# A change to a kernel

A Trainium2 kernel in Tile for eight cores. Each change is traced through the code before it is run; then its result is given, and at the end why.

## The inputs

From the reference program:

~~~python
D_MODEL = 2048
BATCH = 1
SEQ = 128
DEPTH = 1
DEC_BATCH = 1
DEC_SEQ = 256
PAST_LEN = 128
GRID_W = 64
HEAD_DIM = 128
D_MIX = D_MODEL
D_ATTN = D_MIX // 2
D_CONV = D_MIX - D_ATTN
N_HEADS = D_ATTN // HEAD_DIM
N_KV_HEADS = 2
GQA_GROUP = N_HEADS // N_KV_HEADS
D_KV = N_KV_HEADS * HEAD_DIM
CONV_WIDTH = 3
N_EXPERTS = 16
EC_CAPACITY_FACTOR = 2
D_FF_EXPERT = D_MODEL // 2
Q_BLOCK = 128
ROPE_THETA = 10000.0
RMS_EPS = 1e-6
D_IN_PROJ = D_ATTN + 2 * D_KV + 3 * D_CONV
N_MOD = 6
kernel_name = "hybrid_attn_shortconv_ec_moe_dit_step"
_drawn_inputs = setup_float32
def setup_float32(seed: int = 0) -> dict:
    key = jax.random.key(0)
    ks = jax.random.split(key, 24)
    f32 = jnp.float32
    nrm = lambda k, shape, s: jax.random.normal(k, shape, f32) * s
    d_in_s = D_MODEL ** -0.5
    return {
        "x_prompt": nrm(ks[0], (BATCH, SEQ, D_MODEL), 1.0),
        "x_sample": nrm(ks[1], (DEC_BATCH, DEC_SEQ, D_MODEL), 1.0),
        "cache_k": nrm(ks[2], (DEC_BATCH, DEPTH, PAST_LEN, N_KV_HEADS, HEAD_DIM), 1.0),
        "cache_v": nrm(ks[3], (DEC_BATCH, DEPTH, PAST_LEN, N_KV_HEADS, HEAD_DIM), 1.0),
        "c": nrm(ks[4], (DEC_BATCH, D_MODEL), 1.0),
        "c_ctx": nrm(ks[5], (D_MODEL,), 1.0),
        "w_ada": nrm(ks[6], (DEPTH, D_MODEL, N_MOD * D_MODEL), 0.5 * d_in_s),
        "b_ada": nrm(ks[7], (DEPTH, N_MOD * D_MODEL), 0.02),
        "g_norm1": 1.0 + nrm(ks[8], (DEPTH, D_MODEL), 0.02),
        "w_in": nrm(ks[9], (DEPTH, D_MODEL, D_IN_PROJ), d_in_s),
        "g_q": 1.0 + nrm(ks[10], (DEPTH, HEAD_DIM), 0.02),
        "g_k": 1.0 + nrm(ks[11], (DEPTH, HEAD_DIM), 0.02),
        "conv_w": nrm(ks[12], (DEPTH, CONV_WIDTH, D_CONV), CONV_WIDTH ** -0.5),
        "g_attn_out": 1.0 + nrm(ks[13], (DEPTH, D_ATTN), 0.02),
        "g_conv_out": 1.0 + nrm(ks[14], (DEPTH, D_CONV), 0.02),
        "w_out": nrm(ks[15], (DEPTH, D_MIX, D_MODEL), D_MIX ** -0.5),
        "g_norm2": 1.0 + nrm(ks[16], (DEPTH, D_MODEL), 0.02),
        "w_router": nrm(ks[17], (DEPTH, D_MODEL, N_EXPERTS), d_in_s),
        "w_gate": nrm(ks[18], (DEPTH, N_EXPERTS, D_MODEL, D_FF_EXPERT), d_in_s),
        "w_up": nrm(ks[19], (DEPTH, N_EXPERTS, D_MODEL, D_FF_EXPERT), d_in_s),
        "w_down": nrm(ks[20], (DEPTH, N_EXPERTS, D_FF_EXPERT, D_MODEL), D_FF_EXPERT ** -0.5),
    }
def setup_float32(seed=0):
    import zlib
    import numpy as np
    out = dict(_drawn_inputs(seed))
    spreads = {}
    factors = {'g_norm1': 2.997, 'g_q': 8.0, 'g_attn_out': 8.0, 'g_conv_out': 8.0, 'g_norm2': 8.0}
    for name, (base, spread) in spreads.items():
        noise = np.random.default_rng([zlib.crc32(name.encode()), seed]).standard_normal(out[name].shape)
        drawn = base * np.exp(spread * noise) if base else spread * noise
        out[name] = __import__('jax').numpy.asarray(drawn.astype(out[name].dtype))
    for name, factor in factors.items():
        out[name] = (out[name] * factor).astype(out[name].dtype)
    return out
def setup_inputs():
    return {k: jnp.asarray(v).astype(jnp.bfloat16) for k, v in setup_float32(0).items()}
~~~

## The kernel

This version passes the check below. Parts that the changes do not touch are left out, as marked.

~~~python
import numpy as np
import ml_dtypes
from contextlib import ExitStack
from concourse import mybir
import concourse.bass as bass
BF = mybir.dt.bfloat16
F32 = mybir.dt.float32
F16 = mybir.dt.float16
ALU = mybir.AluOpType
ACTF = mybir.ActivationFunctionType
AX = mybir.AxisListType
ALL = ("core_a", "core_b", "hbm")
GROUPS = [list(range(8))]
EPS = 1e-6
def input_shard_spec():
    return {
        "g_norm2": (None, ALL),
        "w_out": (None, None, ALL),
        "w_router": (None, ALL, None),
        "w_gate": (None, ALL, None, None),
        "w_up": (None, ALL, None, None),
        "w_down": (None, ALL, None, None),
    }
def _tables():
    bf = np.zeros((128, 128 + 32), np.float32)
    bf[:, 0:128] = np.eye(128)
    bf[:, 128:160] = np.arange(1, 33)[None, :]
    cs = np.zeros((128, 2, 256), np.float32)
# ... lines 29 to 33 left out
        cs[d, 0] = np.cos(ang)
        cs[d, 1] = np.sin(ang)
# ... lines 36 to 51 left out
def kernel(tc, ins, outs):
    nc = tc.nc
    V, S, G, T, D = nc.vector, nc.scalar, nc.gpsimd, nc.tensor, nc.sync
# ... lines 55 to 58 left out
    SYNC = mybir.DependencyInfo(mybir.DependencyClass.Sync, mybir.DependencyReason.DATA)
    with ExitStack() as es:
        P1 = es.enter_context(tc.sbuf_pool(name="p1", bufs=1))
        W = es.enter_context(tc.sbuf_pool(name="w", bufs=14))
        B12 = es.enter_context(tc.sbuf_pool(name="b12", bufs=2))
        PS = es.enter_context(tc.psum_pool(name="ps", bufs=2))
        def big(name):
            return PS.tile([128, 1024], F32, name=name, tag="big", bufs=2)
        def sm(name, shape=None, dt=F32):
            return PS.tile(shape or [128, 512], dt, name=name, tag="sm", bufs=4)
        def f3(name, shape=None, dt=F32):
            return P1.tile(shape or [128, 2, 384], dt, name=name, tag="f3", bufs=7)
        def k1(name, shape, dt=F32):
            return P1.tile(shape, dt, name=name, tag="k1", bufs=6)
        def o15(name, shape=None, dt=F32):
            return P1.tile(shape or [128, 384], dt, name=name, tag="o15", bufs=8)
        bulk = []
        DEPTH = 4
        def bulk_dma(out, in_):
            i = D.dma_start(out=out, in_=in_)
            if len(bulk) >= DEPTH:
                tc.add_manual_dep(i.ins, bulk[-DEPTH].ins.name, SYNC, reason="pace")
            bulk.append(i)
            return i
# ... lines 83 to 85 left out
        rows = P1.tile([128, 128], BF, name="rows")
        V.memset(rows[64:128, :], 0.0)
        tb = P1.tile([128, 160], BF, name="tb")
# ... lines 89 to 91 left out
        x_sb = B12.tile([128, 3, 2048], BF, name="x_sb", tag="b12")
# ... lines 93 to 100 left out
        G.dma_start(out=rows[32:48, :], in_=ins["g_norm1"].rearrange("o (k p) -> (o k) p", p=128))
        G.dma_start(out=rows[60:62, :], in_=ins["g_norm2"].rearrange("o (b p) -> (o b) p", p=128))
# ... lines 103 to 115 left out
        G.dma_start(out=rows[72:73, :], in_=ins["g_q"][:, :])
        G.dma_start(out=rows[73:74, :], in_=ins["g_k"][:, :])
        role = P1.tile([128, 8], F32, name="role")
        G.dma_start(out=role[:], in_=rl_d[bass.ds(pidg, 1), :, :].rearrange("o p f -> (o p) f"))
        fc = f3("fc", [128, 640])
        G.dma_start(out=fc[:], in_=fc_d[:])
        ck = P1.tile([128, 2, 128], BF, name="ck")
        G.dma_start(out=ck[:], in_=ins["cache_k"][0, 0])
        cv = P1.tile([128, 2, 128], BF, name="cv")
        G.dma_start(out=cv[:], in_=ins["cache_v"][0, 0])
        wr = P1.tile([128, 2, 16], BF, name="wr")
        G.dma_start(out=wr[:], in_=ins["w_router"][0].rearrange("(b p) e -> p b e", p=128))
        ident = tb[:, 0:128]
        iot = tb[:, 128:160]
        cs = fc[:, 0:512].rearrange("p (a b) -> p a b", a=2)
        rotT = fc[:, 512:640]
        wav = ins["w_ada"][0].rearrange("(k p) c -> p k c", p=128)
        def load_cols(src, off, name):
            t = W.tile([128, 16, 256], BF, name=name, tag="w")
            for h in range(4):
                bulk_dma(t[:, 4 * h : 4 * h + 4, :], src[:, 4 * h : 4 * h + 4, bass.ds(off, 256)])
            return t
# ... lines 138 to 158 left out
        wo = W.tile([128, 16, 256], BF, name="wo", tag="w")
# ... lines 160 to 164 left out
        for e in range(2):
            for nm, dst, src in (("g", wg, ins["w_gate"]), ("u", wu, ins["w_up"])):
                v = src[0, e].rearrange("(k p) f -> p k f", p=128)
                for c in range(4):
                    t = W.tile([128, 4, 1024], BF, name=f"w{nm}{e}{c}", tag="w")
# ... lines 170 to 173 left out
            for c in range(4):
                t = W.tile([128, 2, 2048], BF, name=f"wd{e}{c}", tag="w")
# ... lines 176 to 181 left out
        ones = P1.tile([128, 128], BF, name="ones")
        V.memset(ones[:], 1.0)
        onesf = P1.tile([128, 256], F32, name="onesf")
        V.memset(onesf[:], 1.0)
        epsc = P1.tile([128, 1], F32, name="epsc")
        V.memset(epsc[:], EPS)
        SC = 128 ** -0.5
        lsc = P1.tile([128, 1], F32, name="lsc")
        V.memset(lsc[:], float(np.log(SC)))
        ident16 = P1.tile([128, 128], F16, name="ident16")
        V.tensor_copy(ident16[:], ident)
        identf = P1.tile([128, 128], F32, name="identf")
        V.tensor_copy(identf[:], ident)
        affp = P1.tile([128, 2, 64], F32, name="affp")
        V.memset(affp[:], -1.0)
        hx = []
        for e in range(2):
            h_ = P1.tile([128, 8, 64], BF, name=f"hx{e}")
            V.memset(h_[:], 0.0)
            hx.append(h_)
        ss2 = P1.tile([128, 36], F32, name="ss2")
        V.memset(ss2[:], 0.0)
        def rstd_of(out, in_, n, bias=0.0):
            S.activation(out, in_, ACTF.Ln, bias=epsc[:], scale=1.0 / n)
            S.activation(out, out, ACTF.Exp, scale=-0.5, bias=bias)
        ctp = sm("ctp", [128, 128], BF)
        T.transpose(ctp[:, 0:32], rows[0:32, :], ident[0:32, 0:32])
        cnd = P1.tile([128, 2, 16], F32, name="cnd")
        cndf = cnd[:].rearrange("p a b -> p (a b)")
        V.tensor_copy(cndf, ctp[:, 0:32])
        sg = P1.tile([128, 32], F32, name="sg")
# ... lines 213 to 215 left out
        silT = P1.tile([128, 16, 2], F16, name="silT")
        V.tensor_mul(silT[:].rearrange("p k c -> p c k"), cnd[:], sg[:].rearrange("p (c k) -> p c k", c=2))
        rtp = sm("rtp", [128, 128], BF)
        T.transpose(rtp[:], rows[:, :], ident)
        cols = P1.tile([128, 128], F32, name="cols")
        V.tensor_copy(cols[:], rtp[:])
        g1n = cols[:, 32:48]
        bcol = cols[:, 48:60].rearrange("p (b j) -> p j b", b=2)
        g2n = cols[:, 60:62]
        gat = cols[:, 62:64]
        gcv = cols[:, 64:66]
        cwc = cols[:, 66:72].rearrange("p (b w) -> p w b", b=2)
        gqc = cols[:, 72:73]
        gkc = cols[:, 73:74]
        def mod_cols(js, name):
            ps = sm(name + "_ps")
            n = 0
            m = len(js)
            for j in js:
                for b in range(2):
                    for k in range(16):
                        T.matmul(
                            ps[:, n : n + 2],
                            lhsT=wa[j][:, k, b * 128 : b * 128 + 128],
                            rhs=silT[:, k, :],
                            start=(k == 0),
                            stop=(k == 15),
                        )
                    n += 2
            sb = P1.tile([128, m, 2, 2], F32, name=name)
            V.tensor_tensor(
                sb[:],
                ps[:, 0 : 4 * m].rearrange("p (m b c) -> p m b c", b=2, c=2),
                bcol[:, js[0] : js[0] + m, :].unsqueeze(3).to_broadcast([128, m, 2, 2]),
                ALU.add,
            )
            return sb
        ss1 = P1.tile([128, 3], F32, name="ss1")
        r1 = P1.tile([128, 3], F32, name="r1")
        xT = B12.tile([128, 16, 384], F16, name="xT", tag="b12")
        for t in range(3):
            junk = P1.tile([128, 2048], BF, name="xjunk", tag="ys")
            if t == 1:
                V.scalar_tensor_tensor(
                    junk[:], x_sb[:, t, :], 1.0, x_sb[:, t, :], ALU.mult, ALU.mult, accum_out=ss1[:, t : t + 1]
                )
            else:
                S.activation(junk[:], x_sb[:, t, :], ACTF.Square, accum_out=ss1[:, t : t + 1])
            rstd_of(r1[:, t : t + 1], ss1[:, t : t + 1], 2048)
            rd = P1.tile([128, 128], F16, name="rd", tag="rd", bufs=2)
            V.tensor_scalar_mul(rd[:], identf[:], r1[:, t : t + 1])
            for h in range(4):
# ... lines 268 to 278 left out
                if h % 2 == 0:
                    V.tensor_copy(o, tp[:].rearrange("p (k n) -> p k n", k=4))
                else:
                    S.copy(o, tp[:].rearrange("p (k n) -> p k n", k=4))
        mod1 = mod_cols((0, 1), "mod1")
        mods = P1.tile([128, 8, 8], F32, name="mods")
        with tc.collective(replica_groups=GROUPS, shared_outs=[mods[:]], sems=1, stream="e1") as cc:
            inc = cc.remote_dma_broadcast_einops(
                mods[:], mod1[:].rearrange("p m b c -> p (m b c)"), remote_sem=cc.sems[0], repeat="R p f -> S p R f"
            )
            cc.wait_inc(cc.sems[0], inc, acquire=[mods[:]])
        modv = mods[:].rearrange("p r (m b c) -> p r m b c", m=2, b=2)
        A1 = P1.tile([128, 8, 2, 2], F32, name="A1")
# ... lines 292 to 300 left out
        hT = B12.tile([128, 16, 384], F16, name="hT", tag="b12")
# ... lines 302 to 310 left out
                    (V if e == "V" else G).tensor_scalar(hT[:, k, sl], xT[:, k, sl], sc_, sh_, ALU.mult, ALU.add)
                n += 1
        m0, m1 = role[:, 2:3], role[:, 3:4]
        def proj_start():
            ps = big("pj")
            return ps[:].rearrange("p (b n) -> p b n", b=2)
        def proj_blk(pv, s, b):
            for k in range(16):
                T.matmul(
                    pv[:, b, 0:384],
                    lhsT=wi[s][:, k, b * 128 : b * 128 + 128],
                    rhs=hT[:, k, :],
                    start=(k == 0),
                    stop=(k == 15),
                )
        def norm_rope(src, sqin, gcol, f, nm, bias):
            sq = o15(nm + "sq", [128, 384], BF)
            S.activation(sq[:], sqin, ACTF.Square)
            ssp = sm("ssp")
            T.matmul(ssp[:, 0:384], lhsT=ones[:], rhs=sq[:], start=True, stop=True)
            rp = sm("rp")
            T.matmul(rp[:, 0:256], lhsT=rotT, rhs=src[:, 128:384], start=True, stop=True)
            rs = o15(nm + "rs")
            rstd_of(rs[:], ssp[:, 0:384], 128, bias)
            rt = o15(nm + "rt", [128, 256])
            V.tensor_tensor(rt[:], rp[:, 0:256], cs[:, 1], ALU.mult)
            G.tensor_tensor(src[:, 128:384], src[:, 128:384], cs[:, 0], ALU.mult)
            V.tensor_tensor(src[:, 128:384], src[:, 128:384], rt[:], ALU.add)
            V.tensor_tensor(f, src[:], rs[:], ALU.mult)
        pk = proj_start()
        proj_blk(pk, 1, 0)
        proj_blk(pk, 1, 1)
        kraw = f3("kraw")
        S.copy(kraw[:], pk[:, :, 0:384])
        kr = o15("kr")
        V.tensor_scalar_mul(kr[:], pk[:, 0, 0:384], m0)
        V.scalar_tensor_tensor(kr[:], pk[:, 1, 0:384], m1, kr[:], ALU.mult, ALU.add)
        ku = o15("ku")
        G.tensor_scalar_mul(ku[:], kr[:], gkc)
        pq = proj_start()
        proj_blk(pq, 0, 0)
        kf = P1.tile([128, 384], F16, name="kf")
        norm_rope(ku, kr[:], gkc, kf[:], "k", 0.0)
        qraw = f3("qraw")
        qu, qf = [], o15("qf", [128, 2, 384], F16)
        def q_blk(b):
            u = o15(f"qu{b}")
            V.tensor_scalar_mul(u[:], pq[:, b, 0:384], gqc)
            S.activation(qraw[:, b, :], pq[:, b, 0:384], ACTF.Copy, scale=role[:, 1:2])
            return u
        proj_blk(pq, 0, 1)
        u0 = q_blk(0)
        pv_ = proj_start()
        norm_rope(u0, pq[:, 0, 0:384], gqc, qf[:, 0, :], "q0", lsc[:])
        proj_blk(pv_, 2, 0)
        u1 = q_blk(1)
        norm_rope(u1, pq[:, 1, 0:384], gqc, qf[:, 1, :], "q1", lsc[:])
        vraw = f3("vraw")
        vb = o15("vb", [128, 2, 384], BF)
        S.copy(vb[:, 0, :], pv_[:, 0, 0:384])
        proj_blk(pv_, 2, 1)
        S.copy(vb[:, 1, :], pv_[:, 1, 0:384])
        V.tensor_copy(vraw[:], pv_[:, :, 0:384])
        def pick(out, a, b_, shape, nm):
            tmp = P1.tile(shape, F32, name=nm, tag="pk", bufs=2)
            V.tensor_scalar_mul(tmp[:], a, m0)
            V.scalar_tensor_tensor(out, b_, m1, tmp[:], ALU.mult, ALU.add)
        vsel = P1.tile([128, 4, 128], BF, name="vsel")
        pick(vsel[:, 3, :], cv[:, 0, :], cv[:, 1, :], [128, 128], "vtmp2")
        kcs = P1.tile([128, 128], BF, name="kcs")
# ... lines 381 to 383 left out
        kc = P1.tile([128, 128], BF, name="kc")
        V.tensor_copy(kc[:], kcp[:])
        mx = P1.tile([128, 6], F32, name="mx")
        sme = P1.tile([128, 6], F32, name="sme")
        pes, ptt = {}, {}
        units = [(h, t) for h in range(2) for t in (1, 2, 0)]
        for h, t in units:
            n = 128 if t == 0 else 384
            sp = sm("sp")
            if t == 0:
# ... lines 394 to 403 left out
            V.tensor_scalar_mul(pe[:, 0:n], pe[:, 0:n], sme[:, i : i + 1])
            pes[h, t] = pe
        vp = sm("vp", [128, 2, 3, 128], BF)
        for b in range(2):
            for t in range(3):
                T.transpose(vp[:, b, t, :], vb[:, b, t * 128 : t * 128 + 128], ident)
        vt3 = o15("vt3", [128, 3, 128])
        V.tensor_scalar_mul(vt3[:], vp[:, 0], m0)
        V.scalar_tensor_tensor(vsel[:, 0:3, :], vp[:, 1], m1, vt3[:], ALU.mult, ALU.add)
        vout = P1.tile([128, 2, 128], BF, name="vout")
        V.tensor_copy(vout[:], vp[:, :, 0, :])
        tp_ = f3("tpad", [128, 2, 392])
        G.memset(tp_[:], 0.0)
        G.tensor_mul(tp_[:, :, 1:129], kraw[:, :, 0:128], vraw[:, :, 0:128])
        G.tensor_mul(tp_[:, :, 131:387], kraw[:, :, 128:384], vraw[:, :, 128:384])
        cacc = f3("cacc", [128, 2, 388])
        ctm = f3("ctm", [128, 2, 388])
        conv = f3("conv")
        for b in range(2):
            G.tensor_scalar_mul(cacc[:, b, 0:386], tp_[:, b, 0:386], cwc[:, 0, b : b + 1])
            for w in (1, 2):
                G.tensor_scalar_mul(ctm[:, b, 0:386], tp_[:, b, w : w + 386], cwc[:, w, b : b + 1])
                G.tensor_tensor(cacc[:, b, 0:386], cacc[:, b, 0:386], ctm[:, b, 0:386], ALU.add)
            G.tensor_mul(conv[:, b, 0:128], cacc[:, b, 0:128], qraw[:, b, 0:128])
            G.tensor_mul(conv[:, b, 128:384], cacc[:, b, 130:386], qraw[:, b, 128:384])
        gsel = P1.tile([128, 2], F32, name="gsel")
        V.tensor_scalar_mul(gsel[:], gat, role[:, 0:1])
        V.scalar_tensor_tensor(gsel[:], gcv, role[:, 1:2], gsel[:], ALU.mult, ALU.add)
        mraw = f3("mraw")
        mixs = o15("mixs", [128, 2, 384], BF)
        msq = o15("msq", [128, 2, 384], BF)
        mixa = B12.tile([128, 2, 8, 384], BF, name="mixa", tag="b12")
        for h in range(2):
            pts = P1.tile([128, 4, 256], F16, name=f"pt{h}", tag="pt", bufs=2)
# ... lines 438 to 454 left out
            with tc.collective(replica_groups=GROUPS, shared_outs=[mixa[:, h]], sems=1, stream=f"e2{h}") as cc:
                inc = cc.remote_dma_broadcast_einops(
                    mixa[:, h], mixs[:, h, :], remote_sem=cc.sems[0], repeat="R p f -> S p R f"
                )
                cc.wait_inc(cc.sems[0], inc, acquire=[mixa[:, h]])
        sqp = o15("sqp", [128, 2, 128], BF)
        S.activation(sqp[:], kraw[:, :, 0:128], ACTF.Square)
        spp = sm("spp")
        T.matmul(spp[:, 0:256], lhsT=ones[:], rhs=sqp[:].rearrange("p b n -> p (b n)"), start=True, stop=True)
# ... lines 464 to 471 left out
        kout = P1.tile([128, 2, 128], BF, name="kout")
        V.tensor_copy(kout[:].rearrange("p b n -> p (b n)"), kp[:, 0:256])
        D.dma_start(out=outs[2][0, 0], in_=kout[:])
        D.dma_start(out=outs[3][0, 0], in_=vout[:])
        mod2 = mod_cols((3, 4), "mod2")
        g1c = mod_cols((2,), "g1c")
        g2c = mod_cols((5,), "g2c")
        Gc = P1.tile([128, 2, 2], F32, name="Gc")
        V.scalar_tensor_tensor(
            Gc[:], mod2[:, 1], 1.0, g2n.unsqueeze(2).to_broadcast([128, 2, 2]), ALU.add, ALU.mult
        )
        wrf = P1.tile([128, 2, 16], F32, name="wrf")
        G.tensor_copy(wrf[:], wr[:])
        wrG = P1.tile([128, 2, 2, 16], F32, name="wrG")
        for b in range(2):
            for c in range(2):
                G.tensor_scalar_mul(wrG[:, b, c, :], wrf[:, b, :], Gc[:, b, c : c + 1])
        shb = f3("shb", [128, 2, 2, 128])
        G.tensor_copy(
            shb[:].rearrange("p b c n -> p (b c) n"),
            mod2[:, 0].rearrange("p b c -> p (b c)").unsqueeze(2).to_broadcast([128, 4, 128]),
        )
        sq_ps = sm("ssq")
        for c in range(2):
            for b in range(2):
                T.matmul(
                    sq_ps[:, 4 + c * 16 : 20 + c * 16],
                    lhsT=shb[:, b, c, :],
                    rhs=wrf[:, b, :],
                    start=(b == 0),
                    stop=(b == 1),
                )
        for t in range(3):
            for b in range(2):
                T.matmul(
                    sq_ps[:, t : t + 1],
                    lhsT=msq[:, b, t * 128 : t * 128 + 128],
                    rhs=ones[:, 0:1],
                    start=(b == 0),
                    stop=(b == 1),
                )
        V.tensor_copy(ss2[:, 0:3], sq_ps[:, 0:3])
        V.tensor_copy(ss2[:, 4:36], sq_ps[:, 4:36])
        ssa = P1.tile([128, 8, 36], F32, name="ssa")
        with tc.collective(replica_groups=GROUPS, shared_outs=[ssa[:]], sems=1, stream="e2s") as cc:
            inc = cc.remote_dma_broadcast_einops(ssa[:], ss2[:], remote_sem=cc.sems[0], repeat="R p f -> S p R f")
            cc.wait_inc(cc.sems[0], inc, acquire=[ssa[:]])
        xop = sm("xop", [128, 2, 3, 128], BF)
        for b in range(2):
            for t in range(3):
# ... lines 522 to 524 left out
        sa = P1.tile([128, 2, 3], F32, name="sa")
# ... lines 526 to 528 left out
        ra = P1.tile([128, 2, 3], F32, name="ra")
        rstd_of(ra[:], sa[:], 1024)
        rg = [f3("rg0"), f3("rg1")]
        for g in range(2):
            rb = sm("rb")
            for t in range(3):
                dg = P1.tile([128, 128], F32, name="dg", tag="pk", bufs=2)
                V.tensor_scalar_mul(dg[:], identf[:], ra[:, g, t : t + 1])
                T.matmul(rb[:, t * 128 : t * 128 + 128], lhsT=onesf[:, 0:128], rhs=dg[:], start=True, stop=True)
            for b in range(2):
                for c, sl in ((0, slice(0, 128)), (1, slice(128, 384))):
                    S.activation(rg[g][:, b, sl], rb[:, sl], ACTF.Copy, scale=g1c[:, 0, b, c : c + 1])
        pw = [big("pw0"), big("pw1")]
        for h in range(2):
            for b in range(2):
                for r in range(8):
                    g = r // 4
                    T.matmul(
                        pw[b][:, g * 512 : g * 512 + 384],
                        lhsT=wo[:, 2 * r + h, b * 128 : b * 128 + 128],
                        rhs=mixa[:, h, r, :],
                        start=(h == 0 and r % 4 == 0),
                        stop=(h == 1 and r % 4 == 3),
                    )
        x1T = f3("x1T")
        sqx = f3("sqx")
        for b in range(2):
            ta = o15(f"ta{b}")
            tc_ = o15(f"tc{b}")
            V.tensor_tensor(ta[:], pw[b][:, 0:384], rg[0][:, b, :], ALU.mult)
            G.tensor_tensor(ta[:], ta[:], xoT[:, b, :], ALU.add)
            V.tensor_tensor(tc_[:], pw[b][:, 512:896], rg[1][:, b, :], ALU.mult)
            V.tensor_tensor(x1T[:, b, :], ta[:], tc_[:], ALU.add)
            S.activation(sqx[:, b, :], x1T[:, b, :], ACTF.Square)
        oh = B12.tile([128, 3, 16, 64], F16, name="oh", tag="b12")
        G.memset(oh[:], 0.0)
        lg = sm("lg")
        for t in range(3):
            c = 0 if t == 0 else 1
            for b in range(2):
                T.matmul(
                    lg[:, t * 17 : t * 17 + 16],
                    lhsT=x1T[:, b, t * 128 : t * 128 + 128],
                    rhs=wrG[:, b, c, :],
                    start=(b == 0),
                    stop=(b == 1),
                )
        for t in range(3):
            for b in range(2):
                T.matmul(
                    lg[:, t * 17 + 16 : t * 17 + 17],
                    lhsT=sqx[:, b, t * 128 : t * 128 + 128],
                    rhs=onesf[:, 0:1],
                    start=(b == 0),
                    stop=(b == 1),
                )
        s3 = P1.tile([128, 51], F32, name="s3")
        V.tensor_copy(s3[:], lg[:, 0:51])
        r3 = o15("r3", [128, 8, 51])
        with tc.collective(replica_groups=GROUPS, shared_outs=[r3[:]], sems=1, stream="e3") as cc:
            inc = cc.remote_dma_broadcast_einops(r3[:], s3[:], remote_sem=cc.sems[0], repeat="R p f -> S p R f")
            cc.wait_inc(cc.sems[0], inc, acquire=[r3[:]])
        x1 = P1.tile([128, 3, 256], F32, name="x1")
        for t in range(3):
            xp1 = sm("x1p")
            for b in range(2):
                T.transpose(xp1[:, b * 128 : b * 128 + 128], x1T[:, b, t * 128 : t * 128 + 128], identf[:])
            S.copy(x1[:, t, :], xp1[:, 0:256])
        shs = P1.tile([128, 32], F32, name="shs")
        V.tensor_reduce(shs[:], ssa[:, :, 4:36].rearrange("p r f -> p f r"), AX.X, ALU.add)
        l3 = P1.tile([128, 51], F32, name="l3")
        V.tensor_reduce(l3[:], r3[:].rearrange("p r f -> p f r"), AX.X, ALU.add)
        l3v = l3[:].rearrange("p (t f) -> p t f", t=3)
        r2 = P1.tile([128, 3], F32, name="r2")
        rstd_of(r2[:], l3v[:, :, 16], 2048)
        x1n = o15("x1n", [128, 3, 256], F16)
        aff = P1.tile([128, 3, 16], F32, name="aff")
        for t in range(3):
# ... lines 607 to 610 left out
            G.tensor_scalar_mul(x1n[:, t, :], x1[:, t, :], r2[:, t : t + 1])
        am = P1.tile([128, 3], F32, name="am")
# ... lines 613 to 628 left out
        m8 = P1.tile([64, 4, 8], F32, name="m8")
        V.max(out=m8[:, 0, :], in_=aps[0:64, 0:256])
        V.match_replace(out=wk[0][:], in_to_replace=m8[:, 0, :], in_values=aps[0:64, 0:256], imm_value=-2.0)
        V.max(out=m8[:, 1, :], in_=wk[0][:])
        V.match_replace(out=wk[1][:], in_to_replace=m8[:, 1, :], in_values=wk[0][:], imm_value=-2.0)
# ... lines 634 to 646 left out
        rk = P1.tile([128, 3, 16], BF, name="rk")
# ... lines 648 to 683 left out
        with tc.collective(replica_groups=GROUPS, shared_outs=[xr[:]], sems=1, stream="e5") as cc:
# ... lines 685 to 689 left out
            )
            cc.wait_inc(cc.sems[0], inc, acquire=[xr[:]])
        affv = [affp[:, 0, 0:16], affp[:, 0, 32:48], affp[:, 1, 32:48]]
        st = B12.tile([128, 8, 384], F16, name="st", tag="b12")
        for t in range(3):
            G.tensor_tensor(oh[:, t], oh[:, t], affv[t].unsqueeze(2).to_broadcast([128, 16, 64]), ALU.mult)
            tp = sm("stp", [128, 8, 128], F16)
            for r in range(8):
                T.transpose(tp[:, r, :], oh[:, t, 2 * r : 2 * r + 2, :].rearrange("p e s -> p (e s)"), ident16[:])
            S.copy(st[:, :, t * 128 : t * 128 + 128], tp[:])
        g2b = P1.tile([128, 2, 256], F32, name="g2b", tag="pt", bufs=2)
        gps = sm("gps")
        for c in range(2):
            for b in range(2):
                dg = P1.tile([128, 128], F32, name="dg2", tag="pk", bufs=2)
                V.tensor_scalar_mul(dg[:], identf[:], g2c[:, 0, b, c : c + 1])
                T.matmul(
                    gps[:, c * 256 + b * 128 : c * 256 + b * 128 + 128],
                    lhsT=onesf[:, 0:128],
                    rhs=dg[:],
                    start=True,
                    stop=True,
                )
        S.copy(g2b[:].rearrange("p c n -> p (c n)"), gps[:])
        ys = P1.tile([128, 2048], BF, name="ys", tag="ys")
        for e in range(2):
# ... lines 716 to 755 left out
            V.tensor_copy(ys[sl, 0:1024], yp[0][sl, :])
            S.copy(ys[sl, 1024:2048], yp[1][sl, :])
        yr = W.tile([128, 8, 256], BF, name="yr", tag="w")
        with tc.collective(replica_groups=GROUPS, shared_outs=[yr[:]], sems=1, stream="e6") as cc:
# ... lines 760 to 764 left out
            )
            cc.wait_inc(cc.sems[0], inc, acquire=[yr[:]])
        fin = o15("fin", [128, 3, 256], BF)
        for t in range(3):
# ... lines 769 to 777 left out
        ev = B12.tile([128, 3, 8, 256], BF, name="ev", tag="b12")
        with tc.collective(replica_groups=GROUPS, shared_outs=[ev[:]], sems=1, stream="e7") as cc:
            inc = cc.remote_dma_broadcast_einops(ev[:], fin[:], remote_sem=cc.sems[0], repeat="R p t c -> S p t R c")
            cc.wait_inc(cc.sems[0], inc, acquire=[ev[:]])
        D.dma_start(out=outs[0][0], in_=ev[:, 0].rearrange("p r c -> p (r c)"))
        D.dma_start(
# ... lines 784 to 787 left out
~~~

## The check

Each version is built for the chip and then run in the instruction-level simulator with its race detector on. The run must end, and the outputs must be finite and agree with the reference within bounds. A version can fail by a data race, a semaphore race, a deadlock, NaN or inf, wrong values, a read of memory that it has not written, or a refusal by the build. The simulator fills memory that was never written with NaN and refuses most reads of bytes that still belong to an earlier tile. Tile gives a tile its slot at its first write; tiles of one tag take their slots in the order in which the code first writes them, while other ready work may be reordered; a deadlock over slots is found when the kernel is built. The race detector takes semaphore waits and drains, with what follows from them, as order. Queue order serves between TensorE's matmuls and transposes, except in the row-tile case below; on another engine it does not order a compute instruction's write after an earlier compute instruction's read, whatever the distance. It also counts as data races, when nothing orders them, two engines on one PSUM bank and 32-partition quadrant, reads included; two matmuls from different row tiles of one tiling mode into one bank and quadrant; and two Pool instructions in which different Q7 cores both read or both write the same 16 partitions, the cores being counted from each operand's start partition. A wait on an engine's compute instruction covers its earlier compute instructions. Most reads of SBUF or PSUM bytes last written under another tensor's name are refused, padding included.

## Change 1, to the kernel above

~~~diff
--- before.py
+++ after.py
@@ -215,18 +215,6 @@
         V.reciprocal(sg[:], sg[:])
         silT = P1.tile([128, 16, 2], F16, name="silT")
         V.tensor_mul(silT[:].rearrange("p k c -> p c k"), cnd[:], sg[:].rearrange("p (c k) -> p c k", c=2))
-        rtp = sm("rtp", [128, 128], BF)
-        T.transpose(rtp[:], rows[:, :], ident)
-        cols = P1.tile([128, 128], F32, name="cols")
-        V.tensor_copy(cols[:], rtp[:])
-        g1n = cols[:, 32:48]
-        bcol = cols[:, 48:60].rearrange("p (b j) -> p j b", b=2)
-        g2n = cols[:, 60:62]
-        gat = cols[:, 62:64]
-        gcv = cols[:, 64:66]
-        cwc = cols[:, 66:72].rearrange("p (b w) -> p w b", b=2)
-        gqc = cols[:, 72:73]
-        gkc = cols[:, 73:74]
         def mod_cols(js, name):
             ps = sm(name + "_ps")
             n = 0
@@ -250,16 +238,20 @@
                 ALU.add,
             )
             return sb
-        ss1 = P1.tile([128, 3], F32, name="ss1")
+        ss1 = P1.tile([128, 4], F32, name="ss1")
         r1 = P1.tile([128, 3], F32, name="r1")
         xT = B12.tile([128, 16, 384], F16, name="xT", tag="b12")
         for t in range(3):
-            junk = P1.tile([128, 2048], BF, name="xjunk", tag="ys")
             if t == 1:
-                V.scalar_tensor_tensor(
-                    junk[:], x_sb[:, t, :], 1.0, x_sb[:, t, :], ALU.mult, ALU.mult, accum_out=ss1[:, t : t + 1]
-                )
+                for hh in range(2):
+                    junk = big("xjunk1")
+                    xh = x_sb[:, t, hh * 1024 : hh * 1024 + 1024]
+                    V.scalar_tensor_tensor(
+                        junk[:], xh, 1.0, xh, ALU.mult, ALU.mult, accum_out=ss1[:, t + 2 * hh : t + 2 * hh + 1]
+                    )
+                V.tensor_tensor(ss1[:, 1:2], ss1[:, 1:2], ss1[:, 3:4], ALU.add)
             else:
+                junk = P1.tile([128, 2048], BF, name="xjunk", tag="ys")
                 S.activation(junk[:], x_sb[:, t, :], ACTF.Square, accum_out=ss1[:, t : t + 1])
             rstd_of(r1[:, t : t + 1], ss1[:, t : t + 1], 2048)
             rd = P1.tile([128, 128], F16, name="rd", tag="rd", bufs=2)
@@ -280,6 +272,18 @@
                     V.tensor_copy(o, tp[:].rearrange("p (k n) -> p k n", k=4))
                 else:
                     S.copy(o, tp[:].rearrange("p (k n) -> p k n", k=4))
+        rtp = sm("rtp", [128, 128], BF)
+        T.transpose(rtp[:], rows[:, :], ident)
+        cols = P1.tile([128, 128], F32, name="cols")
+        V.tensor_copy(cols[:], rtp[:])
+        g1n = cols[:, 32:48]
+        bcol = cols[:, 48:60].rearrange("p (b j) -> p j b", b=2)
+        g2n = cols[:, 60:62]
+        gat = cols[:, 62:64]
+        gcv = cols[:, 64:66]
+        cwc = cols[:, 66:72].rearrange("p (b w) -> p w b", b=2)
+        gqc = cols[:, 72:73]
+        gkc = cols[:, 73:74]
         mod1 = mod_cols((0, 1), "mod1")
         mods = P1.tile([128, 8, 8], F32, name="mods")
         with tc.collective(replica_groups=GROUPS, shared_outs=[mods[:]], sems=1, stream="e1") as cc:
@@ -323,9 +327,11 @@
                     start=(k == 0),
                     stop=(k == 15),
                 )
-        def norm_rope(src, sqin, gcol, f, nm, bias):
+        def norm_sq(sqin, nm):
             sq = o15(nm + "sq", [128, 384], BF)
             S.activation(sq[:], sqin, ACTF.Square)
+            return sq
+        def norm_rope(src, sq, f, nm, bias):
             ssp = sm("ssp")
             T.matmul(ssp[:, 0:384], lhsT=ones[:], rhs=sq[:], start=True, stop=True)
             rp = sm("rp")
@@ -333,46 +339,46 @@
             rs = o15(nm + "rs")
             rstd_of(rs[:], ssp[:, 0:384], 128, bias)
             rt = o15(nm + "rt", [128, 256])
+            G.tensor_tensor(src[:, 128:384], src[:, 128:384], cs[:, 0], ALU.mult)
             V.tensor_tensor(rt[:], rp[:, 0:256], cs[:, 1], ALU.mult)
-            G.tensor_tensor(src[:, 128:384], src[:, 128:384], cs[:, 0], ALU.mult)
             V.tensor_tensor(src[:, 128:384], src[:, 128:384], rt[:], ALU.add)
             V.tensor_tensor(f, src[:], rs[:], ALU.mult)
         pk = proj_start()
         proj_blk(pk, 1, 0)
         proj_blk(pk, 1, 1)
+        kr = o15("kr")
+        S.activation(kr[:], pk[:, 0, 0:384], ACTF.Copy, scale=m0)
+        V.scalar_tensor_tensor(kr[:], pk[:, 1, 0:384], m1, kr[:], ALU.mult, ALU.add)
         kraw = f3("kraw")
         S.copy(kraw[:], pk[:, :, 0:384])
-        kr = o15("kr")
-        V.tensor_scalar_mul(kr[:], pk[:, 0, 0:384], m0)
-        V.scalar_tensor_tensor(kr[:], pk[:, 1, 0:384], m1, kr[:], ALU.mult, ALU.add)
         ku = o15("ku")
-        G.tensor_scalar_mul(ku[:], kr[:], gkc)
+        V.tensor_scalar_mul(ku[:], kr[:], gkc)
+        ksq = norm_sq(kr[:], "k")
         pq = proj_start()
         proj_blk(pq, 0, 0)
         kf = P1.tile([128, 384], F16, name="kf")
-        norm_rope(ku, kr[:], gkc, kf[:], "k", 0.0)
+        norm_rope(ku, ksq, kf[:], "k", 0.0)
         qraw = f3("qraw")
-        qu, qf = [], o15("qf", [128, 2, 384], F16)
+        qf = o15("qf", [128, 2, 384], F16)
         def q_blk(b):
             u = o15(f"qu{b}")
+            sq = norm_sq(pq[:, b, 0:384], f"q{b}")
             V.tensor_scalar_mul(u[:], pq[:, b, 0:384], gqc)
             S.activation(qraw[:, b, :], pq[:, b, 0:384], ACTF.Copy, scale=role[:, 1:2])
-            return u
+            return u, sq
         proj_blk(pq, 0, 1)
         u0 = q_blk(0)
         pv_ = proj_start()
-        norm_rope(u0, pq[:, 0, 0:384], gqc, qf[:, 0, :], "q0", lsc[:])
         proj_blk(pv_, 2, 0)
         u1 = q_blk(1)
-        norm_rope(u1, pq[:, 1, 0:384], gqc, qf[:, 1, :], "q1", lsc[:])
-        vraw = f3("vraw")
+        norm_rope(*u0, qf[:, 0, :], "q0", lsc[:])
         vb = o15("vb", [128, 2, 384], BF)
         S.copy(vb[:, 0, :], pv_[:, 0, 0:384])
         proj_blk(pv_, 2, 1)
+        norm_rope(*u1, qf[:, 1, :], "q1", lsc[:])
         S.copy(vb[:, 1, :], pv_[:, 1, 0:384])
-        V.tensor_copy(vraw[:], pv_[:, :, 0:384])
         def pick(out, a, b_, shape, nm):
-            tmp = P1.tile(shape, F32, name=nm, tag="pk", bufs=2)
+            tmp = P1.tile(shape, F32, name=nm, tag="pk", bufs=4)
             V.tensor_scalar_mul(tmp[:], a, m0)
             V.scalar_tensor_tensor(out, b_, m1, tmp[:], ALU.mult, ALU.add)
         vsel = P1.tile([128, 4, 128], BF, name="vsel")
@@ -383,13 +389,20 @@
         T.transpose(kcp[:], kcs[:], ident)
         kc = P1.tile([128, 128], BF, name="kc")
         V.tensor_copy(kc[:], kcp[:])
+        tp_ = f3("tpad", [128, 2, 392])
+        G.memset(tp_[:], 0.0)
+        V.tensor_mul(tp_[:, :, 1:129], kraw[:, :, 0:128], pv_[:, :, 0:128])
+        V.tensor_mul(tp_[:, :, 131:387], kraw[:, :, 128:384], pv_[:, :, 128:384])
         mx = P1.tile([128, 6], F32, name="mx")
         sme = P1.tile([128, 6], F32, name="sme")
-        pes, ptt = {}, {}
+        pes = {}
         units = [(h, t) for h in range(2) for t in (1, 2, 0)]
+        spb = None
         for h, t in units:
             n = 128 if t == 0 else 384
-            sp = sm("sp")
+            if h == 1 and t == 1:
+                spb = big("spb")
+            sp = sm("sp") if h == 0 or t == 0 else spb[:, (t - 1) * 512 : t * 512]
             if t == 0:
                 T.matmul(sp[:, 0:128], lhsT=qf[:, h, 0:128], rhs=kf[:, 0:128], start=True, stop=True)
             else:
@@ -403,29 +416,53 @@
             V.reciprocal(sme[:, i : i + 1], sme[:, i : i + 1])
             V.tensor_scalar_mul(pe[:, 0:n], pe[:, 0:n], sme[:, i : i + 1])
             pes[h, t] = pe
-        vp = sm("vp", [128, 2, 3, 128], BF)
+        vp = big("vp")[:, 0:384].bitcast(BF).rearrange("p (b t n) -> p b t n", b=2, t=3)
         for b in range(2):
             for t in range(3):
                 T.transpose(vp[:, b, t, :], vb[:, b, t * 128 : t * 128 + 128], ident)
         vt3 = o15("vt3", [128, 3, 128])
-        V.tensor_scalar_mul(vt3[:], vp[:, 0], m0)
+        S.activation(vt3[:], vp[:, 0], ACTF.Copy, scale=m0)
         V.scalar_tensor_tensor(vsel[:, 0:3, :], vp[:, 1], m1, vt3[:], ALU.mult, ALU.add)
         vout = P1.tile([128, 2, 128], BF, name="vout")
-        V.tensor_copy(vout[:], vp[:, :, 0, :])
-        tp_ = f3("tpad", [128, 2, 392])
-        G.memset(tp_[:], 0.0)
-        G.tensor_mul(tp_[:, :, 1:129], kraw[:, :, 0:128], vraw[:, :, 0:128])
-        G.tensor_mul(tp_[:, :, 131:387], kraw[:, :, 128:384], vraw[:, :, 128:384])
+        S.copy(vout[:], vp[:, :, 0, :])
         cacc = f3("cacc", [128, 2, 388])
-        ctm = f3("ctm", [128, 2, 388])
         conv = f3("conv")
         for b in range(2):
-            G.tensor_scalar_mul(cacc[:, b, 0:386], tp_[:, b, 0:386], cwc[:, 0, b : b + 1])
+            S.activation(cacc[:, b, 0:386], tp_[:, b, 0:386], ACTF.Copy, scale=cwc[:, 0, b : b + 1])
             for w in (1, 2):
-                G.tensor_scalar_mul(ctm[:, b, 0:386], tp_[:, b, w : w + 386], cwc[:, w, b : b + 1])
-                G.tensor_tensor(cacc[:, b, 0:386], cacc[:, b, 0:386], ctm[:, b, 0:386], ALU.add)
+                V.scalar_tensor_tensor(
+                    cacc[:, b, 0:386], tp_[:, b, w : w + 386], cwc[:, w, b : b + 1], cacc[:, b, 0:386], ALU.mult, ALU.add
+                )
             G.tensor_mul(conv[:, b, 0:128], cacc[:, b, 0:128], qraw[:, b, 0:128])
             G.tensor_mul(conv[:, b, 128:384], cacc[:, b, 130:386], qraw[:, b, 128:384])
+        mod2 = mod_cols((3, 4), "mod2")
+        g1c = mod_cols((2,), "g1c")
+        Gc = P1.tile([128, 2, 2], F32, name="Gc")
+        V.scalar_tensor_tensor(
+            Gc[:], mod2[:, 1], 1.0, g2n.unsqueeze(2).to_broadcast([128, 2, 2]), ALU.add, ALU.mult
+        )
+        wrf = P1.tile([128, 2, 16], F32, name="wrf")
+        G.tensor_copy(wrf[:], wr[:])
+        wrG = P1.tile([128, 2, 2, 16], F32, name="wrG")
+        for b in range(2):
+            for c in range(2):
+                G.tensor_scalar_mul(wrG[:, b, c, :], wrf[:, b, :], Gc[:, b, c : c + 1])
+        shb = f3("shb", [128, 2, 2, 128])
+        G.tensor_copy(
+            shb[:].rearrange("p b c n -> p (b c) n"),
+            mod2[:, 0].rearrange("p b c -> p (b c)").unsqueeze(2).to_broadcast([128, 4, 128]),
+        )
+        sh_ps = sm("shp")
+        for c in range(2):
+            for b in range(2):
+                T.matmul(
+                    sh_ps[:, 4 + c * 16 : 20 + c * 16],
+                    lhsT=shb[:, b, c, :],
+                    rhs=wrf[:, b, :],
+                    start=(b == 0),
+                    stop=(b == 1),
+                )
+        V.tensor_copy(ss2[:, 4:36], sh_ps[:, 4:36])
         gsel = P1.tile([128, 2], F32, name="gsel")
         V.tensor_scalar_mul(gsel[:], gat, role[:, 0:1])
         V.scalar_tensor_tensor(gsel[:], gcv, role[:, 1:2], gsel[:], ALU.mult, ALU.add)
@@ -457,6 +494,21 @@
                     mixa[:, h], mixs[:, h, :], remote_sem=cc.sems[0], repeat="R p f -> S p R f"
                 )
                 cc.wait_inc(cc.sems[0], inc, acquire=[mixa[:, h]])
+        sq_ps = sm("ssq")
+        for t in range(3):
+            for b in range(2):
+                T.matmul(
+                    sq_ps[:, t : t + 1],
+                    lhsT=msq[:, b, t * 128 : t * 128 + 128],
+                    rhs=ones[:, 0:1],
+                    start=(b == 0),
+                    stop=(b == 1),
+                )
+        V.tensor_copy(ss2[:, 0:3], sq_ps[:, 0:3])
+        ssa = P1.tile([128, 8, 36], F32, name="ssa")
+        with tc.collective(replica_groups=GROUPS, shared_outs=[ssa[:]], sems=1, stream="e2s") as cc:
+            inc = cc.remote_dma_broadcast_einops(ssa[:], ss2[:], remote_sem=cc.sems[0], repeat="R p f -> S p R f")
+            cc.wait_inc(cc.sems[0], inc, acquire=[ssa[:]])
         sqp = o15("sqp", [128, 2, 128], BF)
         S.activation(sqp[:], kraw[:, :, 0:128], ACTF.Square)
         spp = sm("spp")
@@ -473,49 +525,6 @@
         V.tensor_copy(kout[:].rearrange("p b n -> p (b n)"), kp[:, 0:256])
         D.dma_start(out=outs[2][0, 0], in_=kout[:])
         D.dma_start(out=outs[3][0, 0], in_=vout[:])
-        mod2 = mod_cols((3, 4), "mod2")
-        g1c = mod_cols((2,), "g1c")
-        g2c = mod_cols((5,), "g2c")
-        Gc = P1.tile([128, 2, 2], F32, name="Gc")
-        V.scalar_tensor_tensor(
-            Gc[:], mod2[:, 1], 1.0, g2n.unsqueeze(2).to_broadcast([128, 2, 2]), ALU.add, ALU.mult
-        )
-        wrf = P1.tile([128, 2, 16], F32, name="wrf")
-        G.tensor_copy(wrf[:], wr[:])
-        wrG = P1.tile([128, 2, 2, 16], F32, name="wrG")
-        for b in range(2):
-            for c in range(2):
-                G.tensor_scalar_mul(wrG[:, b, c, :], wrf[:, b, :], Gc[:, b, c : c + 1])
-        shb = f3("shb", [128, 2, 2, 128])
-        G.tensor_copy(
-            shb[:].rearrange("p b c n -> p (b c) n"),
-            mod2[:, 0].rearrange("p b c -> p (b c)").unsqueeze(2).to_broadcast([128, 4, 128]),
-        )
-        sq_ps = sm("ssq")
-        for c in range(2):
-            for b in range(2):
-                T.matmul(
-                    sq_ps[:, 4 + c * 16 : 20 + c * 16],
-                    lhsT=shb[:, b, c, :],
-                    rhs=wrf[:, b, :],
-                    start=(b == 0),
-                    stop=(b == 1),
-                )
-        for t in range(3):
-            for b in range(2):
-                T.matmul(
-                    sq_ps[:, t : t + 1],
-                    lhsT=msq[:, b, t * 128 : t * 128 + 128],
-                    rhs=ones[:, 0:1],
-                    start=(b == 0),
-                    stop=(b == 1),
-                )
-        V.tensor_copy(ss2[:, 0:3], sq_ps[:, 0:3])
-        V.tensor_copy(ss2[:, 4:36], sq_ps[:, 4:36])
-        ssa = P1.tile([128, 8, 36], F32, name="ssa")
-        with tc.collective(replica_groups=GROUPS, shared_outs=[ssa[:]], sems=1, stream="e2s") as cc:
-            inc = cc.remote_dma_broadcast_einops(ssa[:], ss2[:], remote_sem=cc.sems[0], repeat="R p f -> S p R f")
-            cc.wait_inc(cc.sems[0], inc, acquire=[ssa[:]])
         xop = sm("xop", [128, 2, 3, 128], BF)
         for b in range(2):
             for t in range(3):
@@ -529,61 +538,75 @@
         ra = P1.tile([128, 2, 3], F32, name="ra")
         rstd_of(ra[:], sa[:], 1024)
         rg = [f3("rg0"), f3("rg1")]
+        pw = [[sm(f"pw{b}{g}") for g in range(2)] for b in range(2)]
+        def wout(b, g, h):
+            for r in range(4 * g, 4 * g + 4):
+                T.matmul(
+                    pw[b][g][:, 0:384],
+                    lhsT=wo[:, 2 * r + h, b * 128 : b * 128 + 128],
+                    rhs=mixa[:, h, r, :],
+                    start=(h == 0 and r % 4 == 0),
+                    stop=(h == 1 and r % 4 == 3),
+                )
+        for b in range(2):
+            for g in range(2):
+                wout(b, g, 0)
+        rb = big("rb")
         for g in range(2):
-            rb = sm("rb")
             for t in range(3):
-                dg = P1.tile([128, 128], F32, name="dg", tag="pk", bufs=2)
+                dg = P1.tile([128, 128], F32, name="dg", tag="pk", bufs=4)
                 V.tensor_scalar_mul(dg[:], identf[:], ra[:, g, t : t + 1])
-                T.matmul(rb[:, t * 128 : t * 128 + 128], lhsT=onesf[:, 0:128], rhs=dg[:], start=True, stop=True)
+                T.matmul(
+                    rb[:, g * 512 + t * 128 : g * 512 + t * 128 + 128],
+                    lhsT=onesf[:, 0:128],
+                    rhs=dg[:],
+                    start=True,
+                    stop=True,
+                )
             for b in range(2):
-                for c, sl in ((0, slice(0, 128)), (1, slice(128, 384))):
-                    S.activation(rg[g][:, b, sl], rb[:, sl], ACTF.Copy, scale=g1c[:, 0, b, c : c + 1])
-        pw = [big("pw0"), big("pw1")]
-        for h in range(2):
-            for b in range(2):
-                for r in range(8):
-                    g = r // 4
-                    T.matmul(
-                        pw[b][:, g * 512 : g * 512 + 384],
-                        lhsT=wo[:, 2 * r + h, b * 128 : b * 128 + 128],
-                        rhs=mixa[:, h, r, :],
-                        start=(h == 0 and r % 4 == 0),
-                        stop=(h == 1 and r % 4 == 3),
+                for c, lo, hi in ((0, 0, 128), (1, 128, 384)):
+                    S.activation(
+                        rg[g][:, b, lo:hi], rb[:, g * 512 + lo : g * 512 + hi], ACTF.Copy, scale=g1c[:, 0, b, c : c + 1]
                     )
         x1T = f3("x1T")
-        sqx = f3("sqx")
+        sqx = o15("sqx", [128, 2, 384], BF)
         for b in range(2):
             ta = o15(f"ta{b}")
             tc_ = o15(f"tc{b}")
-            V.tensor_tensor(ta[:], pw[b][:, 0:384], rg[0][:, b, :], ALU.mult)
+            wout(b, 0, 1)
+            V.tensor_tensor(ta[:], pw[b][0][:, 0:384], rg[0][:, b, :], ALU.mult)
             G.tensor_tensor(ta[:], ta[:], xoT[:, b, :], ALU.add)
-            V.tensor_tensor(tc_[:], pw[b][:, 512:896], rg[1][:, b, :], ALU.mult)
+            wout(b, 1, 1)
+            V.tensor_tensor(tc_[:], pw[b][1][:, 0:384], rg[1][:, b, :], ALU.mult)
             V.tensor_tensor(x1T[:, b, :], ta[:], tc_[:], ALU.add)
             S.activation(sqx[:, b, :], x1T[:, b, :], ACTF.Square)
         oh = B12.tile([128, 3, 16, 64], F16, name="oh", tag="b12")
         G.memset(oh[:], 0.0)
-        lg = sm("lg")
-        for t in range(3):
-            c = 0 if t == 0 else 1
-            for b in range(2):
+        s3 = P1.tile([128, 51], F32, name="s3")
+        s3a = P1.tile([128, 51], F32, name="s3a")
+        for b in range(2):
+            lg = sm("lg")
+            for t in range(3):
+                c = 0 if t == 0 else 1
                 T.matmul(
                     lg[:, t * 17 : t * 17 + 16],
                     lhsT=x1T[:, b, t * 128 : t * 128 + 128],
                     rhs=wrG[:, b, c, :],
-                    start=(b == 0),
-                    stop=(b == 1),
-                )
-        for t in range(3):
-            for b in range(2):
+                    start=True,
+                    stop=True,
+                )
+            for t in range(3):
                 T.matmul(
                     lg[:, t * 17 + 16 : t * 17 + 17],
                     lhsT=sqx[:, b, t * 128 : t * 128 + 128],
-                    rhs=onesf[:, 0:1],
-                    start=(b == 0),
-                    stop=(b == 1),
-                )
-        s3 = P1.tile([128, 51], F32, name="s3")
-        V.tensor_copy(s3[:], lg[:, 0:51])
+                    rhs=ones[:, 0:1],
+                    start=True,
+                    stop=True,
+                )
+            if b == 0:
+                V.tensor_copy(s3a[:], lg[:, 0:51])
+            else:
+                V.tensor_tensor(s3[:], lg[:, 0:51], s3a[:], ALU.add)
         r3 = o15("r3", [128, 8, 51])
         with tc.collective(replica_groups=GROUPS, shared_outs=[r3[:]], sems=1, stream="e3") as cc:
             inc = cc.remote_dma_broadcast_einops(r3[:], s3[:], remote_sem=cc.sems[0], repeat="R p f -> S p R f")
@@ -594,6 +617,21 @@
             for b in range(2):
                 T.transpose(xp1[:, b * 128 : b * 128 + 128], x1T[:, b, t * 128 : t * 128 + 128], identf[:])
             S.copy(x1[:, t, :], xp1[:, 0:256])
+        g2c = mod_cols((5,), "g2c")
+        g2b = P1.tile([128, 2, 256], F32, name="g2b", tag="pt", bufs=2)
+        gps = sm("gps")
+        for c in range(2):
+            for b in range(2):
+                dg = P1.tile([128, 128], F32, name="dg2", tag="pk", bufs=4)
+                V.tensor_scalar_mul(dg[:], identf[:], g2c[:, 0, b, c : c + 1])
+                T.matmul(
+                    gps[:, c * 256 + b * 128 : c * 256 + b * 128 + 128],
+                    lhsT=onesf[:, 0:128],
+                    rhs=dg[:],
+                    start=True,
+                    stop=True,
+                )
+        S.copy(g2b[:].rearrange("p c n -> p (c n)"), gps[:])
         shs = P1.tile([128, 32], F32, name="shs")
         V.tensor_reduce(shs[:], ssa[:, :, 4:36].rearrange("p r f -> p f r"), AX.X, ALU.add)
         l3 = P1.tile([128, 51], F32, name="l3")
@@ -608,7 +646,7 @@
             V.scalar_tensor_tensor(
                 aff[:, t, :], l3v[:, t, 0:16], r2[:, t : t + 1], shs[:, c * 16 : c * 16 + 16], ALU.mult, ALU.add
             )
-            G.tensor_scalar_mul(x1n[:, t, :], x1[:, t, :], r2[:, t : t + 1])
+            S.mul(x1n[:, t, :], x1[:, t, :], r2[:, t : t + 1])
         am = P1.tile([128, 3], F32, name="am")
         V.tensor_reduce(am[:], aff[:], AX.X, ALU.max)
         V.tensor_tensor(aff[:], aff[:], am[:].unsqueeze(2).to_broadcast([128, 3, 16]), ALU.subtract)
@@ -697,20 +735,6 @@
             for r in range(8):
                 T.transpose(tp[:, r, :], oh[:, t, 2 * r : 2 * r + 2, :].rearrange("p e s -> p (e s)"), ident16[:])
             S.copy(st[:, :, t * 128 : t * 128 + 128], tp[:])
-        g2b = P1.tile([128, 2, 256], F32, name="g2b", tag="pt", bufs=2)
-        gps = sm("gps")
-        for c in range(2):
-            for b in range(2):
-                dg = P1.tile([128, 128], F32, name="dg2", tag="pk", bufs=2)
-                V.tensor_scalar_mul(dg[:], identf[:], g2c[:, 0, b, c : c + 1])
-                T.matmul(
-                    gps[:, c * 256 + b * 128 : c * 256 + b * 128 + 128],
-                    lhsT=onesf[:, 0:128],
-                    rhs=dg[:],
-                    start=True,
-                    stop=True,
-                )
-        S.copy(g2b[:].rearrange("p c n -> p (c n)"), gps[:])
         ys = P1.tile([128, 2048], BF, name="ys", tag="ys")
         for e in range(2):
             res = []
@@ -753,8 +777,9 @@
                         start=(f == 0),
                         stop=(f == 7),
                     )
-            V.tensor_copy(ys[sl, 0:1024], yp[0][sl, :])
-            S.copy(ys[sl, 1024:2048], yp[1][sl, :])
+            for i in range(2):
+                V.tensor_copy(ys[sl, i * 1024 : i * 1024 + 512], yp[i][sl, 0:512])
+                S.copy(ys[sl, i * 1024 + 512 : i * 1024 + 1024], yp[i][sl, 512:1024])
         yr = W.tile([128, 8, 256], BF, name="yr", tag="w")
         with tc.collective(replica_groups=GROUPS, shared_outs=[yr[:]], sems=1, stream="e6") as cc:
             inc = cc.remote_dma_broadcast_einops(
~~~

### Trace

1. The diff, hunk by hunk.
   - `rtp`/`cols` and its views move below the x loop (tag `sm`).
   - `ss1` grows to 4 columns. For t=1 the junk output becomes two `big` PSUM tiles.
   - `norm_rope` splits into `norm_sq` plus the rest. `kr` starts on ScalarE, `ku` moves to VectorE. `vraw` and `ctm` go (tag `f3`). `pk` goes to `bufs=4`.
   - `tp_` is built early, by VectorE from `pv_`. The h=1 scores for t=1,2 go into `spb` (`big`). `vp` becomes a bitcast `big`. The convolution uses ScalarE and VectorE.
   - `mod2`, `g1c`, `Gc`, `wrG`, `shb` and the shift matmuls move to just before `gsel`; `ssq` and e2s move before `sqp`.
   - `pw` becomes four `sm` tiles filled by `wout`. `rb` becomes one `big`. `sqx` becomes BF in `o15`. `lg` is split by b with `s3a`. `g2c`/`g2b` move after x1. `x1n` moves to ScalarE. The `ys` copies split by bank.

2. Moved `cols`. Is any view used before it is made? `mod_cols` reads `bcol` only when called, first at `mod1`, which follows the new place. `g1n` has no printed use in the loop; lines 268 to 278 are left out. `rows` is still written by its earlier DMAs and memset. The printed uses all follow the write.

3. Square sum of t=1. hh=0 reads x columns 0:1024 and accumulates to `ss1[:, 1:2]`; hh=1 reads 1024:2048 and accumulates to column 1+2=3. Then column 1 = 1 + 3, and `rstd_of` reads it. Columns 0 and 2 come from ScalarE. The junk is 1024 F32, 4096 bytes, two banks, a 4-byte dtype as the Trainium skill's PSUM page demands for VectorE writes. Both inputs are SBUF and start at partition 0. Column 3 exists in the wider `ss1`. Correct.

4. PSUM capacity: `big` 2 x 2 banks + `sm` 4 x 1 = 8, unchanged.
   Slots of `big` in first-write order: xjunk1, xjunk1, pk, pq, pv_, spb, vp, rb, later xp and yp.
   - pv_ takes pk's slot once kr and kraw have read it.
   - spb can take pq's slot; pq's last readers are in `q_blk(1)`, earlier in the code.
   - vp needs pv_ or spb. pv_ is last read by the two `V.tensor_mul` into `tp_`, written before the units; these need only kraw, the memset and pv_.
   - rb needs one of spb and vp, both read out by then.
   No holder waits on a later tile.

5. `spb`: t=1 gives columns 0:512 (bank 0), t=2 gives 512:1024 (bank 1); t=0 uses `sm`. Every score row is at most 384 wide, so each stays in its bank. The softmax lines 394 to 403 are partly left out; a slice supports the same `sp[:, 0:n]` indexing as the tile.

6. `vp`: 384 F32 columns bitcast are 768 BF = 2 x 3 x 128, 1536 bytes in one bank. Transpose output is BF like its input, each run 128 even elements, 4-byte aligned. The bank's bits are cleared by each transpose, but nothing accumulates there. Do the ScalarE `vt3` and `vout` reads collide with VectorE's read of `vp[:, 1]`? vt3 precedes the VectorE op by data. `vout` and that op are two readers of one bank in one tensor, and Tile orders such pairs. Closed by that bank tracking.

7. `o15`, 8 slots, new order: x_own, kr, ku, ksq, krs, krt, q0sq, qu0, q1sq, qu1, q0rs, q0rt, qf, vb, q1rs, q1rt. The ninth, q1sq, needs kr, free after ku and ksq. qu1 can take ksq's after the ssp matmul; q0rs, q0rt and qf can take krt's, krs's and ku's, vb q0sq's. q1rs and q1rt take q0rt's, q0rs's or qu0's once qf[:, 0] is written. Each release precedes its taker. Later, ta0, tc0, sqx, ta1, tc1, r3 follow: tc0 dies after x1T[:, 0], and at most about five are live. sqx is 2*384*2 = 1536 bytes, below r3's 1632.

8. `f3`, 7 slots: fc, kraw, qraw, tpad, cacc, conv, shb fill all seven. mraw needs one: fc is last read by the rope products, qraw, tpad and cacc by the convolution. Those precede it and none depends on mraw. Afterwards rg0, rg1, x1T find conv, shb, mraw gone. Two removed tiles make this looser than before.

9. Convolution: tp_ is 392 wide; w=2 reads 2:388. Data sit at 1:129 and 131:387, zeros elsewhere by `G.memset`. In-place STT reads and writes the same cacc elements. cacc 130:386 is fully written. `V.tensor_mul(tp_..., kraw, pv_)` has one PSUM input, which is allowed; on a chip, with two the second would read zeros. GpSimd touches no PSUM: its new neighbours read cacc, qraw, wr, mod2, all SBUF.

10. Early modulation: `ss2[:, 4:36]` from `sh_ps`, `ss2[:, 0:3]` later from `sq_ps`, column 3 from the initial memset. Every column is written before e2s sends. For sh_ps, groups for c=0 close before c=1 starts, so clearing bits does no harm. Same for sq_ps with t = 0, 1, 2.

11. `pw`: four `sm` slots, all taken by h=0 accumulations and held open. Does anything in `sm` have to be first written before they finish? Between lie rb (`big`) and dg (`pk`), and nothing in `sm`. Then b=0: wout(0,0,1) ends group r=3 with stop; VectorE reads; likewise g=1, b=1. `lg` comes after and takes pw00's slot. First matmul h=0, r=0 (or r=4) has start; h=1, r=0 has neither flag and adds. One open group per bank, so rb's starts in other banks clear nothing of pw. Would be a deadlock had rb stayed in `sm`; it did not.

12. `rb`: g=0 in columns 0:384, g=1 in 512:896; reads `g*512+lo : g*512+hi` give the same ranges. Single start/stop matmuls, disjoint columns. Correct.

13. `lg`: for each b, columns t*17..t*17+15 and t*17+16 cover 0..50. s3 = lg(b=1) + s3a, equal to the old accumulation. BF sqx pairs with BF `ones`. Precision: each square rounds within 2^-8, averaged over 2048 terms, so the rms shifts by some 4e-5; with logits near 8 that is about 3e-4. A token at the capacity edge could swap, but the effect is narrow. Small risk left.

14. `g2c` later: wa[5] keeps a `w` slot past e3. Expert 0 needs twelve slots; four are spare and the rest come from wa, wi, wo. g2c precedes the expert matmuls and needs no expert tile: no cycle. g2b takes `pt` third, after pt0, and 2*256*4 = 2048 bytes equals pt's size. Any other `pt` or `pk` user would be in left-out lines; the three printed `pk` tiles all say 4.

15. `x1n` on ScalarE: F32 input, [128,1] scale, F16 SBUF output: legal. `ys`: VectorE takes bank 0 and ScalarE bank 1 of each yp[i], destinations 0:512, 512:1024, 1024:1536, 1536:2048, no overlap and no shared bank.

16. Space: `pk` adds 1024 bytes, s3a about 224. The total cannot be formed with `k1` shapes left out; growth is small.

17. Weighing. No certain fault was found. The riskiest new access is the set of four held-open `pw` banks beside `rb`; it is closed by `rb = big("rb")`. Next come the two engines on vp's bank, closed by Tile's same-bank ordering. Leftovers are BF sqx near a routing edge and the space total. The forecast is a pass.

Verdict before the run: it passes the check (chance of passing: 80 in 100).

### Result

The version passed the check.

## Why change 1 passed

A near version deadlocked:

~~~text
concourse.bass_interp.DeadlockException: Deadlock detected!
Tile wu00_214 (needed by I-215, InstDMACopy from kernel.py::78) is waiting for a slot of tag 'w' of pool 'w' (bufs=14); all of that tag's slots are held by wa0_141, wa1_146, wa2_179, wa3_169, wa4_174, wa5_189, wg00_194, wg01_199, wg02_204, wg03_209, wi0_156, wi1_151, wi2_161, wo_184.
If the tiles on a line above must be live at the same time, raise bufs= for their tag or give some of them another tag.
Core 0, ins I-220, InstDMACopy from kernel.py::78 deadlocked waiting for instruction I-215, InstDMACopy from kernel.py::78 to complete in instruction I-220
[cut]
~~~

From that version to this one:

~~~diff
--- before.py
+++ after.py
@@ -239,13 +239,16 @@
             )
             return sb
-        ss1 = P1.tile([128, 3], F32, name="ss1")
+        ss1 = P1.tile([128, 4], F32, name="ss1")
         r1 = P1.tile([128, 3], F32, name="r1")
         xT = B12.tile([128, 16, 384], F16, name="xT", tag="b12")
         for t in range(3):
             if t == 1:
-                junk = W.tile([128, 2048], BF, name="xjunk1", tag="w")
-                V.scalar_tensor_tensor(
-                    junk[:], x_sb[:, t, :], 1.0, x_sb[:, t, :], ALU.mult, ALU.mult, accum_out=ss1[:, t : t + 1]
-                )
+                for hh in range(2):
+                    junk = big("xjunk1")
+                    xh = x_sb[:, t, hh * 1024 : hh * 1024 + 1024]
+                    V.scalar_tensor_tensor(
+                        junk[:], xh, 1.0, xh, ALU.mult, ALU.mult, accum_out=ss1[:, t + 2 * hh : t + 2 * hh + 1]
+                    )
+                V.tensor_tensor(ss1[:, 1:2], ss1[:, 1:2], ss1[:, 3:4], ALU.add)
             else:
                 junk = P1.tile([128, 2048], BF, name="xjunk", tag="ys")
~~~

The place closest to breaking is where the t=1 square sum puts its junk. By the stated check, tiles of one tag are first written in code order, and a tag's slots must free up for the next tile. In the near version, `xjunk1` has tag `w`, written in the code after every weight tile: ten of `wa`, `wi`, `wo`, then twelve per expert. Its first write therefore waits behind all of them.

The message names fourteen holders: six `wa`, three `wi`, `wo` and four `wg0`. `wu00` waits for a slot. The expert tiles free only after the experts run. Their input needs `hT`, hence `r1`, hence `ss1[:, 1:2]`, which only the `xjunk1` instruction produces. That closes a cycle. `wa0` was still held too, likely because `mod1_ps` is first written after the t=1 transposes, whose lines are left out.

`junk = big("xjunk1")` breaks the cycle. In the printed code the two junk tiles are the first of tag `big`, so both slots are empty, and nothing reads the junk afterwards. The halves go to columns 1 and 3 of the widened `ss1`, and `V.tensor_tensor` adds them before `rstd_of`. In the passing kernel before change 1, tag `ys` kept junk out of the `w` queue.

On a chip. No chip run of this version is shown, and a pass in the simulator leaves that open.

The trace in hindsight. The forecast was right. Step 4 decided it: it lists `big` in first-write order, with both `xjunk1` tiles ahead of `pk`. It did not say what a longer queue, such as tag `w`, would have done, and step 17 ranked the `pw` banks first instead. Step 11's remark that `rb` in `sm` would deadlock is sound but not run. Steps 5 and 14 leaned on left-out lines, and step 13's logits near 8 were an estimate, in line with the factor of 8 on `g_norm2`, and not a measured value. The pass settles, for the simulator and these inputs, the space doubt of step 16 and the routing-edge doubt of step 13.

To carry over. When a scratch tile is given another pool tag, list which tiles of that tag the code writes first, and check that enough of the tag's slots are free or can be freed without work that needs the scratch instruction's result.
